# A change to a kernel

A Trainium2 kernel in raw Bass. Each change is traced through the code before it is run; then its result is given, and at the end why.

## The inputs

From the reference program:

~~~python
D_MODEL = 2048
BATCH = 1
SEQ = 256
DEPTH = 1
CHUNK = 64
MIX_WIDTH = D_MODEL
RET_HEADS = 4
RET_DIM = MIX_WIDTH // 2 // RET_HEADS
RET_WIDTH = RET_HEADS * RET_DIM
ATT_Q_HEADS = 16
ATT_KV_HEADS = 2
ATT_GROUP = ATT_Q_HEADS // ATT_KV_HEADS
ATT_DIM = (MIX_WIDTH - RET_WIDTH) // ATT_Q_HEADS
ATT_WIDTH = ATT_Q_HEADS * ATT_DIM
ATT_KV_WIDTH = ATT_KV_HEADS * ATT_DIM
WINDOW = 128
WINDOW_CHUNKS = WINDOW // CHUNK
D_FF = 5632
CONV_WIDTH = 3
RET_ROT_BASE = 10000.0
EPS = 1e-6
IN_WIDTH = 4 * RET_WIDTH + ATT_WIDTH + 2 * ATT_KV_WIDTH
N_MOD = 6
kernel_name = "hybrid_retention_swa_convglu_adaln"
_drawn_inputs = setup_inputs
def setup_inputs(seed: int = 0) -> dict:
    key = jax.random.key(seed)
    ks = jax.random.split(key, 20)
    f32 = jnp.float32
    n = lambda k, shape, s: jax.random.normal(k, shape, f32) * s
    return {
        "x": n(ks[0], (BATCH, SEQ, D_MODEL), 1.0),
        "c": n(ks[1], (BATCH, D_MODEL), 1.0),
        "w_ada": n(ks[2], (DEPTH, D_MODEL, N_MOD * D_MODEL), 0.5 * D_MODEL ** -0.5),
        "b_ada": n(ks[3], (DEPTH, N_MOD * D_MODEL), 0.02),
        "g_mix": 1.0 + n(ks[4], (DEPTH, D_MODEL), 0.05),
        "w_in": n(ks[5], (DEPTH, D_MODEL, IN_WIDTH), D_MODEL ** -0.5),
        "b_in": n(ks[6], (DEPTH, IN_WIDTH), 0.02),
        "sinks": n(ks[7], (DEPTH, ATT_Q_HEADS), 1.0),
        "w_out": n(ks[8], (DEPTH, MIX_WIDTH, D_MODEL), MIX_WIDTH ** -0.5),
        "g_ffn": 1.0 + n(ks[9], (DEPTH, D_MODEL), 0.05),
        "w_up": n(ks[10], (DEPTH, D_MODEL, 2 * D_FF), D_MODEL ** -0.5),
        "w_conv": n(ks[11], (DEPTH, CONV_WIDTH, D_FF), CONV_WIDTH ** -0.5),
        "b_conv": n(ks[12], (DEPTH, D_FF), 0.02),
        "w_down": n(ks[13], (DEPTH, D_FF, D_MODEL), D_FF ** -0.5),
        "w_final_ada": n(ks[14], (D_MODEL, 2 * D_MODEL), 0.5 * D_MODEL ** -0.5),
        "b_final_ada": n(ks[15], (2 * D_MODEL,), 0.02),
        "g_final": 1.0 + n(ks[16], (D_MODEL,), 0.05),
    }
def setup_inputs(seed=0):
    import zlib
    import numpy as np
    out = dict(_drawn_inputs(seed))
    spreads = {}
    factors = {'g_mix': 4.289, 'b_in': 6.597, 'sinks': 8.0, 'g_ffn': 3.695, 'b_conv': 8.0}
    for name, (base, spread) in spreads.items():
        noise = np.random.default_rng([zlib.crc32(name.encode()), seed]).standard_normal(out[name].shape)
        drawn = base * np.exp(spread * noise) if base else spread * noise
        out[name] = __import__('jax').numpy.asarray(drawn.astype(out[name].dtype))
    for name, factor in factors.items():
        out[name] = (out[name] * factor).astype(out[name].dtype)
    return out
~~~

## The kernel

This version passes the check below. Parts that the changes do not touch are left out, as marked.

~~~python
from contextlib import ExitStack
import numpy as np
import concourse.bass as bass
from concourse import mybir
F32 = mybir.dt.float32
F32R = mybir.dt.float32r
ALU = mybir.AluOpType
ACT = mybir.ActivationFunctionType
P = 128
D, S, FF = 2048, 256, 5632
CHUNK = 64
KT = D // P
TT = S // P
RH, RD = 4, 256
AH, AKV, AD = 16, 2, 64
FT = FF // P
EPS = 1e-6
GW = 1024
RING = 4
# ... lines 20 to 26 left out
STEP_RQB = 4 * FRONT
STEP_RK, STEP_RV, STEP_RG, STEP_WO0, STEP_WO1, STEP_UP = (STEP_RQB + KT // 2 + KT * i for i in range(6))
HEAD_BANK = (5, 6, 7, 4)
UG = FF // (GW // 2)
STEP_DN = STEP_UP + UG * KT
STEPS = STEP_DN + 2 * FT
LOOP = 8
# ... lines 34 to 39 stand in the diff
    with ctx:
        def sb(name, shape, dt=F32):
            return ctx.enter_context(nc.sbuf_tensor(name, shape, dt))
        def sem(name):
            return ctx.enter_context(nc.semaphore(name))
# ... lines 45 to 54 left out
        ident = sb("ident", [P, P])
        ones = sb("ones", [P, P])
        c_act = sb("c_act", [P, KT])
        c_pad = sb("c_pad", [P, KT, 32])
# ... lines 59 to 67 left out
        smx = sb("smx", [P, 6, 16])
        aqT = arena[:, 0:2048].rearrange("p (i s) -> p i s", s=S)
        k2 = arena[:, 2048:2560].rearrange("p (i s) -> p i s", s=S)
        av = arena[:, 2560:2816].rearrange("p (t d) -> p t d", d=P)
        cs = arena[:, 2816:3328].rearrange("p (i s) -> p i s", s=S)
        p0 = arena[:, 3328:4352].rearrange("p (h k) -> p h k", k=P)
        p1 = arena[:, 4352:6400].rearrange("p (h k) -> p h k", k=S)
# ... lines 75 to 83 left out
        avT = arena[:, 11520:11520 + S]
# ... lines 85 to 94 left out
        ps = ctx.enter_context(nc.psum_tensor("ps", [P, 8, 512], F32))
# ... lines 96 to 105 left out
        ada_in = [sem(f"ada_in{i}") for i in range(2 * RING)]
        bias_in = sem("bias_in")
        hi_ready = sem("hi_ready")
        lo_ready = sem("lo_ready")
        step_done = sem("step_done")
# ... lines 111 to 116 stand in the diff
        cact_ready = sem("cact_ready")
        ones_ready = sem("ones_ready")
# ... lines 119 to 128 left out
        aq_ready = sem("aq_ready")
        k2_ready = sem("k2_ready")
        vt_ps = sem("vt_ps")
        av_ready = sem("av_ready")
# ... lines 133 to 135 left out
        sc_ps = sem("sc_ps")
        sc_done = sem("sc_done")
        nm_ready = sem("nm_ready")
        exp_done = sem("exp_done")
        esink = sem("esink")
        p_norm = sem("p_norm")
        pt_ps = sem("pt_ps")
        pt_done = sem("pt_done")
        pt_used = sem("pt_used")
        att_ready = sem("att_ready")
# ... lines 146 to 180 left out
            return raw[:, raw_slot(step), step % 2 * GW:(step % 2 + 1) * GW]
        def raw_value(step):
# ... lines 183 to 198 stand in the diff
            return job % 4 if job < JOB_GT2 else (job - JOB_GT2) % 4
# ... lines 200 to 205 stand in the diff
        def _(sp):
            def load(chunk, src, k=2):
# ... lines 208 to 214 left out
            sp.dma_start(ident[:, :], eye[:, :]).then_inc(rows_in, 16)
# ... lines 216 to 288 left out
            sp.dma_start(g_fin, g_final.rearrange("(a n) -> a n", a=1).broadcast_to([P, D])).then_inc(gfin_in, 16)
# ... lines 290 to 298 left out
        def _(pool):
# ... lines 300 to 302 left out
            def column(job):
                if job < JOB_SH2:
                    return job * 512
                part = {JOB_SH2: 3 * D, JOB_SC2: 4 * D, JOB_GT1: 2 * D, JOB_GT2: 5 * D, JOB_FSC: D, JOB_FSH: 0}
                return part[job - job % 2] + (job % 2) * GW
            def start_acc(job):
                a, col = acc[:, acc_of(job), :], column(job)
                before = [j for j in range(job) if acc_of(j) == acc_of(job)]
                if before and before[-1] < JOB_GT1:
                    pool.wait_ge(ada_red, before[-1] + 1)
                elif before:
# ... lines 314 to 323 stand in the diff
                    pool.dma_start(a[0:1, :], b_final_ada[col:col + GW].rearrange("(a n) -> a n", a=1)).then_inc(bias_in, 16)
            def load_unit(job, k, slot):
                col, dst = column(job), ada_of_slot(slot).rearrange("p (a n) -> p a n", a=1)
                if job < JOB_SH2:
                    src = ada_2k[:, bass.ds(k, 1), :, col:col + 512]
                    dst = dst.rearrange("p a (s n) -> p a s n", s=2)
                else:
                    src = (ada_k if job < JOB_FSC else fin_k)[:, bass.ds(k, 1), col:col + GW]
                pool.dma_start(dst, src).then_inc(ada_in[slot], 16)
            def eight_units(job, turn):
                for i in range(2 * RING):
                    if i % 2 == 0 and (job or turn):
                        pool.wait_ge(ada_pe, turn * RING + (PAIRS * job - RING + i // 2 + 1))
# ... lines 337 to 347 stand in the diff
            nc.gpsimd.memset(pick[:, :], 0.0).then_inc(ones_ready, 1)
            pool.wait_ge(ones_ready, 2)
            for j in range(4):
                nc.gpsimd.memset(pick[32 * j:32 * (j + 1), j % 2:j % 2 + 1], 1.0).then_inc(ones_ready, 1)
            pool.wait_ge(ones_ready, 6)
# ... lines 353 to 374 stand in the diff
                act.wait_ge(raw_in[raw_slot(step)], raw_value(step))
                if step >= RING:
                    act.wait_ge(step_done, step - RING + 1)
                nc.scalar.activation(whi[:, step % RING, :], raw_of(step), ACT.Copy).then_inc(hi_ready, 1)
            def hi_turn(i, step0, steps):
# ... lines 380 to 382 left out
                nc.scalar.activation(whi[:, i % RING, :], raw_of(step0 + i),
                                     ACT.Copy).then_inc(hi_ready, 1)
# ... lines 385 to 387 left out
            def modulate(k, kind, src, tmp_base, h_base):
                if k >= 2:
                    act.wait_ge(hlo_ready, h_base + k - 1)
                nc.scalar.activation(mod_tmp[:, k % 2, :], src, ACT.Identity, scale=mod_col[:, kind, k:k + 1],
                                     bias=mod_col[:, kind + 1, k:k + 1]).then_inc(tmp_ready, 1)
                act.wait_ge(tmp_ready, tmp_base + k + 1)
                nc.scalar.activation(hhi[:, k, :], mod_tmp[:, k % 2, :], ACT.Copy).then_inc(hhi_ready, 1)
# ... lines 395 to 422 left out
            def queries():
                act.wait_ge(step_done, AQ_STEPS[-1] + 1)
                for i in range(8):
                    nc.scalar.activation(aqT[:, i, :], ps[:, i // 2, (i % 2) * S:(i % 2 + 1) * S], ACT.Identity,
                                         bias=conv_col2[:, 2 * FT + i:2 * FT + i + 1]).then_inc(aq_ready, 1)
# ... lines 428 to 433 left out
            def key_heads():
                act.wait_ge(step_done, STEP_RQB)
                for head in range(AKV):
                    src = slice(AD * head, AD * (head + 1))
                    for half in range(2):
                        nc.scalar.activation(k2[AD * half:AD * (half + 1), head, :], ps[src, 4, 0:S], ACT.Identity,
                                             bias=conv_col2[src, 2 * FT + 8:2 * FT + 9]).then_inc(k2_ready, 1)
                nc.scalar.activation(avT, ps[:, 4, S:2 * S], ACT.Identity,
                                     bias=conv_col2[:, 2 * FT + 9:2 * FT + 10]).then_inc(k2_ready, 1)
            def exps(batch, part):
                act.wait_ge(nm_ready, 2 * batch + 2)
                for i in range(8 * part, 8 * part + 8):
                    pt = (p0, p1)[i % 2][:, i // 2, :]
                    nc.scalar.activation(pt, pt, ACT.Exp, bias=smx[:, 2, i:i + 1], scale=AD ** -0.5,
# ... lines 448 to 456 stand in the diff
                if n >= 2:
                    act.wait_ge(pt_used, n - 1)
                nc.scalar.activation(pT[:, h % 2, :], ps[:, h % 2, 0:320], ACT.Copy).then_inc(pt_done, 1)
# ... lines 460 to 467 left out
            def mix_hi(b):
                act.wait_ge(mixt_ps, b + 1)
                nc.scalar.activation(hhi[:, 2 * b:2 * b + 2, :].rearrange("p k s -> p (k s)"), ps[:, 4 + b, :],
                                     ACT.Copy).then_inc(hhi_ready, 1)
            for p in range(STEP_WO0 - STEP_RQB):
# ... lines 473 to 475 left out
                elif p == 2:
                    key_heads()
                elif p == 3:
                    retention_in(RQA_STEPS[-1] + 1, qT, 0, rq_raw, range(2))
                elif p == 10:
                    retention_in(STEP_RK, qT, 0, rq_raw, range(2, RH))
                elif p in (11, 12):
                    exps(0, p - 11)
                elif p == 26:
# ... lines 485 to 490 stand in the diff
                    probs_out(0, p - 16)
# ... lines 492 to 499 left out
                if 51 <= p < 55:
                    i = p - 51
                    act.wait_ge(att_ready, 2 * i + 2)
# ... lines 503 to 597 left out
        def _(dve):
            links = [0]
            def link(ins):
                links[0] += 1
                ins.then_inc(dve_link, 1)
                dve.wait_ge(dve_link, links[0])
# ... lines 604 to 611 left out
            def ada_row(a, w, c_col):
                nc.vector.scalar_tensor_tensor(a, w, c_col, a, ALU.mult, ALU.add).then_inc(ada_acc, 1)
            def ada(job, k):
# ... lines 615 to 637 stand in the diff
                        ins = nc.vector.tensor_copy(dst, src)
# ... lines 639 to 645 stand in the diff
            def h_lo(k, base):
                dve.wait_ge(hhi_ready, base + k + 1)
                return nc.vector.tensor_tensor(hlo[:, k, :], mod_tmp[:, k % 2, :], hhi[:, k, :],
                                               ALU.subtract).then_inc(hlo_ready, 1)
            def rstd_of(dst, src, n):
                link(nc.vector.tensor_scalar(dst, src, 1.0 / n, EPS, ALU.mult, ALU.add))
                nc.vector.reciprocal(dst, dst).then_inc(var_ready, 1)
            dve.wait_ge(ssq_ready, 2)
            rstd_of(rstd[:, 0:2], ssq[:, 0:2], D)
            dve.wait_ge(rstd_ready, 1)
            for t in range(TT):
                nc.vector.tensor_scalar(xn1[:, t, :], xb[:, t, :], rstd[:, t:t + 1], None, ALU.mult).then_inc(xn_ready, 1)
# ... lines 658 to 663 left out
            for dst, col, count in ((g_col[:, :, :].rearrange("p i k -> p (i k)"), 0, 2 * KT), (conv_col[:, :], 32, 2 * FT),
                                    (conv_col2[:, :], 128, 2 * FT + 10),
                                    (rqk_col[:, :, :].rearrange("p e h -> p (e h)"), 256, 16)):
# ... lines 667 to 673 stand in the diff
                pe_rows(job)
                mod_cols(job, 7, 8 * job)
# ... lines 676 to 679 left out
                    if job == 3 and i > 3:
                        unit(i - 4)
# ... lines 682 to 688 stand in the diff
                if i == 0:
                    dve.wait_ge(raw_done, 2 * RH)
# ... lines 691 to 693 left out
                    ins = nc.vector.tensor_tensor(rot_tmp[:, 0], od, sin, ALU.mult)
                elif i == 1:
                    ins = nc.vector.tensor_tensor(rot_tmp[:, 1], ev, sin, ALU.mult)
                elif i == 2:
                    dve.wait_ge(rot_done, n + 2)
                    ins = nc.vector.tensor_tensor(ev, ev, cos, ALU.mult)
                elif i == 3:
                    ins = nc.vector.tensor_tensor(od, od, cos, ALU.mult)
                elif i == 4:
                    dve.wait_ge(rot_done, n + 3)
                    ins = nc.vector.tensor_tensor(ev, ev, rot_tmp[:, 0], ALU.subtract)
                else:
                    dve.wait_ge(rot_done, n + 4)
                    ins = nc.vector.tensor_tensor(od, od, rot_tmp[:, 1], ALU.add)
                ins.then_inc(rot_done, 1)
            def scores_out(batch, i):
# ... lines 710 to 716 stand in the diff
                sk = sink_b[:, 8 * batch:8 * batch + 8].rearrange("p (h a) -> p h a", a=1).broadcast_to([P, 8, 2])
                def pair(r):
                    return smx[:, r, :].rearrange("p (h a) -> p h a", a=2)
# ... lines 720 to 740 stand in the diff
            for p in range(STEP_WO0 - STEP_RQB):
# ... lines 742 to 754 stand in the diff
                    for i in range(3 * (p - 25), min(3 * (p - 24), 16)):
                        scores_out(1, i)
                    if p == 30:
# ... lines 758 to 771 stand in the diff
                    t = p - 42
                    for b in range(2):
                        nc.vector.tensor_tensor(v_sb[:, t, b * 512:(b + 1) * 512], ps[:, 4 + 2 * t + b, :],
                                                gate[:, b * 512:(b + 1) * 512], ALU.add).then_inc(v_ready, 1)
                elif p in (47, 49, 51, 53):
# ... lines 777 to 779 left out
                    nc.vector.tensor_tensor(sT[:, h, :], ps[:, 4 + h, 0:384], dec[:, h, :], ALU.mult).then_inc(st_ready, 1)
# ... lines 781 to 785 left out
            for i in range(KT):
                lo(STEP_WO0 + i)
                if i == 2:
                    dve.wait_ge(step_done, STEP_WO0)
                    for n in range(4):
                        t, b = n // 2, n % 2
                        nc.vector.tensor_tensor(g_sb[:, t, b * 512:(b + 1) * 512], ps[:, n, :],
                                                gate[:, GW + b * 512:GW + (b + 1) * 512], ALU.add).then_inc(g_raw, 1)
# ... lines 794 to 796 left out
                elif i in (5, 6):
                    dve.wait_ge(rstd_ready, 2)
                    dve.wait_ge(g_ready, 2)
                    for n in range(4 * (i - 5), 4 * (i - 5) + 4):
                        h, t = n // 2, n % 2
                        g = g_sb[:, t, h * RD:(h + 1) * RD]
                        nc.vector.scalar_tensor_tensor(g, ps[:, 4 + h, t * RD:(t + 1) * RD], rstd[:, n:n + 1], g,
                                                       ALU.mult, ALU.mult).then_inc(mix_ready, 1)
# ... lines 805 to 810 left out
                for _ in range(units_at(STEP_WO0 - STEP_RQB + i)):
                    unit(units)
                    units += 1
            def residual(n, bank0, part, gt_base, res_tmp):
                t, b = (n % 4) // 2, 2 * (n // 4) + n % 2
                dve.wait_ge(gt_ready, gt_base + b + 1)
                link(nc.vector.tensor_tensor(res_tmp, ps[:, bank0 + n % 4, :], gate[:, b * 512:(b + 1) * 512], ALU.mult))
                xs = xb[:, t, b * 512:(b + 1) * 512]
                nc.vector.tensor_tensor(xs, xs, res_tmp, ALU.add).then_inc(part, 1)
                dve.wait_ge(part, n + 1)
            dve.wait_ge(x_again, 16)
            for i in range(KT):
# ... lines 823 to 829 stand in the diff
                lo(step)
            for n in range(4, 8):
                dve.wait_ge(*((out_ps, n - 3) if n < 7 else (step_done, STEP_UP)))
                residual(n, 4, x1_part, 0, res1_tmp)
            def total_rstd(done):
                dve.wait_ge(done, 8)
                s = ssq[:, 8:16].rearrange("p (g t b) -> p t g b", g=2, t=2)
                half = ssq[:, 0:4].rearrange("p (t b) -> p t b", t=2)
                link(nc.vector.tensor_tensor(half, s[:, :, 0, :], s[:, :, 1, :], ALU.add))
                link(nc.vector.tensor_tensor(rstd[:, 0:2].rearrange("p (t b) -> p t b", b=1), half[:, :, 0:1], half[:, :, 1:2],
                                             ALU.add))
# ... lines 841 to 845 left out
            for b in range(4):
                cb = slice(b * 512, (b + 1) * 512)
                nc.vector.tensor_scalar(xn[:, 0, cb], xb[:, 0, cb], rstd[:, 0:1], None, ALU.mult).then_inc(xn2_dve, 1)
# ... lines 849 to 933 left out
            for t in range(TT):
                for q in range(2):
# ... lines 936 to 941 left out
                    else:
                        link(nc.vector.scalar_tensor_tensor(xs, xs, rstd[:, t:t + 1], g_fin[:, GW:D], ALU.mult, ALU.mult))
                        nc.vector.tensor_tensor(blocks, blocks, ps[:, 2:4, :], ALU.add).then_inc(y_ready, 1)
        @block.tensor
        def _(pe):
# ... lines 947 to 950 left out
            def columns(slot, k, start, bank_of, cols=None, order=range(4), free=None):
                for b in order:
                    if free and free[b]:
                        pe.wait_ge(*free[b])
                    for m in (2 * b, 2 * b + 1):
                        c0 = cols(m) if cols else slice(m * P, (m + 1) * P)
                        last = passes(bank_of(b)[:, (m % 2) * S:(m % 2 + 1) * S],
                                      (whi[:, slot, c0], wlo[:, slot, c0]), (hhi[:, k, :], hlo[:, k, :]),
                                      start and m % 2 == 0, True)
                last.then_inc(step_done, 1)
            def tokens(slot, k, start, bank0, order=range(4), free=None, final=False):
                for n in order:
# ... lines 963 to 965 left out
                    ts, cb = slice(t * P, (t + 1) * P), slice(b * 512, (b + 1) * 512)
                    last = passes(ps[:, bank0 + n, :], (hhi[:, k, ts], hlo[:, k, ts]),
                                  (whi[:, slot, cb], wlo[:, slot, cb]), start, True)
                    if final and n < 3:
# ... lines 970 to 980 stand in the diff
            def sum_rows(job, bank0, done):
                pe.wait_ge(ada_acc, rows_before(job + 1))
                for b in range(2):
# ... lines 984 to 998 stand in the diff
            pe.wait_ge(cact_ready, 2)
            for n in range(4):
                ada_pair(0, n)
            pe.wait_ge(rows_in, 16 * 9)
            pe.wait_ge(xn_ready, TT)
            for k in range(KT):
                if k == 14:
                    pe.wait_ge(xt_even, 1)
                for t in range(TT):
                    c0 = (k % 2) * S + t * P
                    last = nc.tensor.transpose(ps[:, x_bank(k // 2), c0:c0 + P], xn1[:, t, k * P:(k + 1) * P], ident[:, :])
                if k % 2:
                    last.then_inc(xt_ps, 1)
            pe.wait_ge(xt_even, 4)
            pe.wait_ge(xt_odd, 4)
            for col, n, src in ((0, 2 * KT, rows[0:2 * KT, 0, 0:P]), (32, 2 * FT, rows[0:2 * FT, 1, 0:P]),
                                (128, 2 * FT + 10, rows[0:2 * FT + 10, 2, 0:P]), (256, 8, rows[0:8, 3, 0:RD:2]),
                                (264, 8, rows[0:8, 3, 1:RD:2])):
                nc.tensor.transpose(ps[:, 4, col:col + n], src, ident[0:n, 0:n]).then_inc(cols_ps, 1)
            def keys_values(n):
                pe.wait_ge(lo_ready, AK_STEPS[n] + 1)
                slot = AK_STEPS[n] % RING
                for i in range(AK_TILES):
                    k, c0 = AK_TILES * n + i, i * AKV_W
                    for part in range(2):
                        c = slice(c0 + part * P, c0 + (part + 1) * P)
                        last = passes(ps[:, 4, part * S:(part + 1) * S], (whi[:, slot, c], wlo[:, slot, c]),
# ... lines 1026 to 1032 left out
            def two_heads(step, k0, heads, free=None):
                pe.wait_ge(lo_ready, step + 1)
                slot = step % RING
                for h in heads:
                    if free and h == heads[-1]:
                        pe.wait_ge(*free)
                    for kk in range(2):
                        for e in range(2):
                            first = kk * (GW // 2) + (h - heads[0]) * RD
                            c = slice(first + e, first + RD, 2)
                            last = passes(ps[:, HEAD_BANK[h], e * S:(e + 1) * S], (whi[:, slot, c], wlo[:, slot, c]),
# ... lines 1044 to 1050 left out
            for job in range(4):
# ... lines 1052 to 1062 left out
                if job < 3:
                    ada_pair(job + 1, 2)
                att_queries(k + 2)
                if job < 3:
                    ada_pair(job + 1, 3)
                att_queries(k + 3)
                if job < 3:
                    for n in range(4, 8):
                        ada_pair(job + 1, n)
                two_heads(RQA_STEPS[2 * job + 1], k + 2, (0, 1))
# ... lines 1073 to 1089 stand in the diff
                nc.tensor.matmul(o[:, P:2 * P], v1, pr[:, 192:320], start=False, stop=False, skip_group_check=True)
                last = nc.tensor.matmul(o[:, P:P + 64], v0, pr[:, P:192], start=False, stop=True, skip_group_check=True)
                last.then_inc(pt_used, 1)
            def att_head(batch, h):
                n = 8 * batch + h
                if h < 8:
                    pe.wait_ge(p_norm, 16 * batch + 2 * h + 2)
                    if h >= 2:
                        pe.wait_ge(pt_done, n - 1)
                    bank = ps[:, h % 2, :]
                    nc.tensor.transpose(bank[:, 0:P], p0[:, h, :], ident[:, :])
                    nc.tensor.transpose(bank[:, P:192], p1[0:64, h, 0:P], ident[0:64, 0:64])
                    nc.tensor.transpose(bank[:, 192:320], p1[:, h, P:2 * P], ident[:, :]).then_inc(pt_ps, 1)
                if h:
                    att_values(batch, h - 1)
            def ret_scores(h):
                for m, cols in ((0, slice(0, S)), (1, slice(P, S))):
                    o = ps[:, 4 + h, m * S:m * S + cols.stop - cols.start]
                    for e in range(2):
                        last = nc.tensor.matmul(o, kT[:, h, e, m * P:(m + 1) * P], qT[:, h, e, cols],
                                                start=m == 0 and e == 0, stop=e == 1, skip_group_check=True)
                last.then_inc(st_ps, 1)
            def ret_values(h):
# ... lines 1113 to 1116 left out
                nc.tensor.matmul(o[:, RD:2 * RD], sT[:, h, P:2 * P], v0, start=False, stop=False, skip_group_check=True)
                nc.tensor.matmul(o[:, RD:2 * RD], sT[:, h, S:S + P], v1, start=False, stop=True, skip_group_check=True)\
# ... lines 1119 to 1129 stand in the diff
                    pe.wait_ge(lo_ready, step + 1)
                    if step < STEP_RV:
                        columns(step % RING, k, k == 0, lambda b: ps[:, HEAD_BANK[b], :], split_dims, order, freed.get(step))
                    elif step < STEP_RG:
# ... lines 1134 to 1149 stand in the diff
                    if p == 22:
                        pe.wait_ge(att_ready, 4)
                    for i in range(3 * (p - 22), min(3 * (p - 21), 16)):
                        att_scores(1, i)
                elif 34 <= p < 39:
# ... lines 1155 to 1163 stand in the diff
                        pe.wait_ge(v_ready, 4)
                    ret_scores((p - 44) // 2)
                elif p in (49, 51, 53, 55):
                    ret_values((p - 49) // 2)
            for i in range(KT):
# ... lines 1169 to 1172 left out
                if i in (5, 6):
                    for b in (2 * (i - 5), 2 * (i - 5) + 1):
                        pe.wait_ge(mix_ready, 2 * b + 2)
                        for j in range(4):
                            k, t = 2 * b + j // 2, j % 2
                            last = nc.tensor.transpose(ps[:, 4 + b, j * P:(j + 1) * P], g_sb[:, t, k * P:(k + 1) * P],
                                                       ident[:, :])
                        last.then_inc(mixt_ps, 1)
# ... lines 1181 to 1190 left out
            def x_tiles(k0):
# ... lines 1192 to 1196 left out
                for k in (k0, k0 + 1):
                    for t in range(TT):
                        c0 = (k % 2) * S + t * P
                        last = nc.tensor.transpose(ps[:, (k // 2) % 4, c0:c0 + P], xn[:, t, k * P:(k + 1) * P], ident[:, :])
# ... lines 1201 to 1274 left out
~~~

## The check

Each version is built for the chip and then run in the instruction-level simulator with its race detector on. The run must end, and the outputs must be finite and agree with the reference within bounds. A version can fail by a data race, a semaphore race, a deadlock, NaN or inf, wrong values, a read of memory that it has not written, or a refusal by the build. The simulator fills memory that was never written with NaN and refuses most reads of bytes that still belong to an earlier tile.

## Change 1, to the kernel above

~~~diff
--- before.py
+++ after.py
@@ -34,6 +34,10 @@
 ADA_PAIRS = 4
 JOB_SH2, JOB_SC2, JOB_GT1, JOB_GT2, JOB_FSC, JOB_FSH = 4, 6, 8, 10, 12, 14
 JOBS = 16
+JOB_DVE = JOB_SH2 + 1
+MIXED = [(JOB_DVE + n // KT, n % KT, False) if i < 4 else (JOB_SH2, 2 * g + i - 4, True)
+         for g in range(KT // 2) for i, n in enumerate([4 * g, 4 * g + 1, 4 * g + 2, 4 * g + 3, 0, 0])]
+PAIR_AT = [4 * n + 1 for n in range(KT // 2)]
 def build(nc, x, c, w_ada, b_ada, g_mix, w_in, b_in, sinks, w_out, g_ffn, w_up, w_conv, b_conv,
           w_down, w_final_ada, b_final_ada, g_final, rot, decay, masks, eye, out):
     ctx = ExitStack()
@@ -111,6 +115,8 @@
         acc_zero = sem("acc_zero")
         ada_acc = sem("ada_acc")
         ada_pe = sem("ada_pe")
+        ada_rows = sem("ada_rows")
+        den_ready = sem("den_ready")
         pad_zero = sem("pad_zero")
         ada_red = sem("ada_red")
         mod_ready = sem("mod_ready")
@@ -183,16 +189,22 @@
             chunks = range(raw_slot(step), step // 2 + 1, RING)
             return sum(32 if STEP_UP <= 2 * chunk < STEP_DN or 2 * chunk < STEP_RQB else 16 for chunk in chunks)
         def rows_before(job):
-            return job if type(job) is int and job < JOB_SH2 else KT * job - 15 * JOB_SH2
+            return KT * job - KT * JOB_DVE
         def bias_value(job):
-            return 32 * (job + 1) if type(job) is int and job < JOB_SH2 else 16 * job + 16 * (JOB_SH2 + 1)
+            return 32 * (job + 1) if type(job) is int and job <= JOB_SH2 else 16 * job + 16 * (JOB_DVE + 1)
         PAIRS = KT // 2
+        def mixed_at(job, k):
+            return [(j, n) for j, n, _ in MIXED].index((job, k))
         def ada_slot(job, k):
-            return k % (2 * RING) if job < JOB_SH2 else k % RING
+            return k % (2 * RING) if job < JOB_SH2 else mixed_at(job, k) % RING if job <= JOB_SC2 else k % RING
         def ada_of_slot(slot):
             return ada_raw[:, slot, :] if slot < RING else ada_more[slot - RING]
         def ada_value(job, k):
-            return 16 * (2 * job + k // 8 + 1) if job < JOB_SH2 else 16 * (4 * job - 8 + k // RING + 1)
+            if job < JOB_SH2:
+                return 16 * (2 * job + k // 8 + 1)
+            if job <= JOB_SC2:
+                return 16 * (2 * JOB_SH2 + mixed_at(job, k) // RING + 1)
+            return 16 * (4 * job - 8 + k // RING + 1)
         def x_bank(b):
             return (0, 1, 2, 3, 4, 5, 6, 0)[b]
         def acc_of(job):
@@ -200,6 +212,8 @@
         def mod_parts(job):
             if job < JOB_SH2:
                 return [(1, 4 * job, 4, slice(0, 8, 2)), (0, 4 * job, 4, slice(1, 8, 2))]
+            if job == JOB_SH2:
+                return [(3, 0, 4, slice(0, 8, 2)), (3, 4, 4, slice(1, 8, 2))]
             return [(3 if job < JOB_SC2 else 2, 8 * (job % 2), 8, slice(0, 8))]
         H_ATT, H_RET, H_UP, H_ACT = KT, KT + 4, KT + 8, 2 * KT + 8
         @block.sync
@@ -314,10 +328,10 @@
                     pool.wait_ge(gt_ps, 2 * (before[-1] - JOB_GT1 + 1))
                 nc.gpsimd.memset(a, 0.0).then_inc(acc_zero, 1)
                 pool.wait_ge(acc_zero, job + 1)
-                if job < JOB_SH2:
+                if job <= JOB_SH2:
                     for j in range(2):
-                        pool.dma_start(a[32 * j:32 * j + 1, 0:512], b_ada[0:1, j * D + col:j * D + col + 512])\
-                            .then_inc(bias_in, 16)
+                        first = col + j * (D if job < JOB_SH2 else 512)
+                        pool.dma_start(a[32 * j:32 * j + 1, 0:512], b_ada[0:1, first:first + 512]).then_inc(bias_in, 16)
                 elif job < JOB_FSC:
                     pool.dma_start(a[0:1, :], b_ada[0:1, col:col + GW]).then_inc(bias_in, 16)
                 else:
@@ -337,11 +351,19 @@
                     load_unit(job, turn * 8 + i, i)
             def four_units(job, turn):
                 for i in range(RING):
-                    if job == JOB_SH2 and type(turn) is int:
-                        pool.wait_ge(ada_pe, PAIRS * JOB_SH2 - RING + i // 2 + 1)
+                    pool.wait_ge(ada_acc, turn * RING + (rows_before(job) - RING + i + 1))
+                    load_unit(job, turn * RING + i, i)
+            def mixed_units():
+                for u, (job, k, _) in enumerate(MIXED):
+                    if u < RING:
+                        pool.wait_ge(ada_pe, PAIRS * JOB_SH2 - RING + u // 2 + 1)
                     else:
-                        pool.wait_ge(ada_acc, turn * RING + (rows_before(job) - RING + i + 1))
-                    load_unit(job, turn * RING + i, i)
+                        job0, k0, on_pe = MIXED[u - RING]
+                        if on_pe:
+                            pool.wait_ge(ada_pe, PAIRS * JOB_SH2 + k0 // 2 + 1)
+                        else:
+                            pool.wait_ge(ada_acc, rows_before(job0) + k0 + 1)
+                    load_unit(job, k, u % RING)
             nc.gpsimd.memset(c_pad[:, :, :], 0.0).then_inc(pad_zero, 1)
             start_acc(0)
             nc.gpsimd.memset(ones[:, :], 1.0).then_inc(ones_ready, 1)
@@ -353,22 +375,28 @@
             def next_acc(job):
                 pool.wait_ge(bias_in, bias_value(job))
                 start_acc(job + 1)
-            early = (0, 1, 2, 4, 5, 6, 8)
-            for job in range(JOBS):
-                if job in (0, JOB_SH2):
-                    (four_units if job else eight_units)(job, 0)
-                if job in early:
+            eight_units(0, 0)
+            next_acc(0)
+            eight_units(0, 1)
+            for job in range(1, JOB_SH2):
+                next_acc(job)
+                with pool.Fori(0, 2) as turn:
+                    eight_units(job, turn)
+                if job == JOB_SH2 - 1:
+                    next_acc(JOB_SH2)
+                    next_acc(JOB_DVE)
+            mixed_units()
+            for job in range(JOB_SC2, JOBS - 1):
+                early = job in (JOB_SC2, JOB_GT1)
+                if early:
                     next_acc(job)
-                if job == 0:
-                    eight_units(0, 1)
-                elif job < JOB_SH2:
-                    with pool.Fori(0, 2) as turn:
-                        eight_units(job, turn)
-                else:
-                    with pool.Fori(1 if job == JOB_SH2 else 0, KT // RING) as turn:
+                if job > JOB_SC2:
+                    with pool.Fori(0, KT // RING) as turn:
                         four_units(job, turn)
-                if job not in early and job < JOBS - 1:
+                if not early:
                     next_acc(job)
+            with pool.Fori(0, KT // RING) as turn:
+                four_units(JOBS - 1, turn)
         @block.scalar
         def _(act):
             def hi(step):
@@ -448,9 +476,14 @@
                                          accum_out=smx[:, 3, i:i + 1]).then_inc(exp_done, 1)
                 if part:
                     nc.scalar.activation(smx[:, 4, :], smx[:, 4, :], ACT.Exp).then_inc(esink, 1)
+            def normalise(batch, part):
+                act.wait_ge(den_ready, batch + 1)
+                for i in range(4 * part, 4 * part + 4):
+                    pt = (p0, p1)[i % 2][:, i // 2, :]
+                    nc.scalar.activation(pt, pt, ACT.Copy, scale=smx[:, 5, i:i + 1]).then_inc(p_norm, 1)
             def att_tile(n):
                 act.wait_ge(pt_used, 2 * n + 2)
-                nc.scalar.activation(aqT[:, n, :], ps[:, 2 + n % 2, 0:S], ACT.Copy).then_inc(att_ready, 1)
+                nc.scalar.activation(aqT[:, n, :], ps[:, 2, (n % 2) * S:(n % 2 + 1) * S], ACT.Copy).then_inc(att_ready, 1)
             def probs_out(batch, h):
                 n = 8 * batch + h
                 act.wait_ge(pt_ps, n + 1)
@@ -485,6 +518,10 @@
                     retention_in(STEP_RV, kT, 1, rk_raw)
                 elif p in (32, 33):
                     exps(1, p - 32)
+                elif 13 <= p < 17:
+                    normalise(0, p - 13)
+                elif 34 <= p < 38:
+                    normalise(1, p - 34)
                 elif p == 41:
                     act.dma_start(dec, decay[:, :, :]).then_inc(dec_in, 16)
                 if 16 <= p < 24:
@@ -615,23 +652,24 @@
                 if k == 0:
                     dve.wait_ge(bias_in, bias_value(job))
                 dve.wait_ge(ada_in[ada_slot(job, k)], ada_value(job, k))
-                dve.wait_ge(ada_acc, rows_before(job) + k)
+                if rows_before(job) + k:
+                    dve.wait_ge(ada_acc, rows_before(job) + k)
                 ada_row(acc[:, acc_of(job), :], ada_of_slot(ada_slot(job, k)), c_act[:, k:k + 1])
             def pe_rows(job):
                 dve.wait_ge(bias_in, bias_value(job))
                 dve.wait_ge(ada_pe, PAIRS * (job + 1))
                 a = acc[:, acc_of(job), 0:512]
-                nc.vector.tensor_tensor(a, ps[:, 7, :], a, ALU.add).then_inc(ada_acc, 1)
+                nc.vector.tensor_tensor(a, ps[:, 7 if job < JOB_SH2 else 3, :], a, ALU.add).then_inc(ada_rows, 1)
             def ada_turn(job, buf, turn, i):
                 if i == 0:
-                    dve.wait_ge(bias_in, job * 16 + 16 * (JOB_SH2 + 1))
-                dve.wait_ge(ada_in[i], job * 64 + turn * 16 + ada_value(JOB_SH2, 0) - 64 * JOB_SH2)
+                    dve.wait_ge(bias_in, bias_value(job))
+                dve.wait_ge(ada_in[i], job * 64 + turn * 16 + ada_value(JOB_GT2, 0) - 64 * JOB_GT2)
                 dve.wait_ge(ada_acc, rows_before(job) + turn * RING + i)
                 ada_row(acc[:, bass.ds(buf, 1), :], ada_raw[:, i:i + 1, :], c_act[:, bass.ds(turn * RING + i, 1)])
             def mod_cols(job, bank, col0):
                 dve.wait_ge(ada_red, job + 1)
                 parts = mod_parts(job)
-                for kind, k, count, cols in parts:
+                for n, (kind, k, count, cols) in enumerate(parts):
                     src = ps[:, bank, col0:col0 + 8][:, cols]
                     dst = mod_col[:, kind, k:k + count]
                     if kind % 2:
@@ -639,7 +677,7 @@
                     else:
                         ins = nc.vector.scalar_tensor_tensor(dst, src, 1.0, g_col[:, kind // 2, k:k + count],
                                                              ALU.add, ALU.mult)
-                    if kind == parts[-1][0]:
+                    if n == len(parts) - 1:
                         ins.then_inc(mod_ready, 1)
                     else:
                         link(ins)
@@ -667,7 +705,7 @@
                 nc.vector.tensor_copy(dst, ps[:, 4, col:col + count]).then_inc(cols_ready, 1)
             dve.wait_ge(cols_ready, 4)
             def unit(n):
-                ada(4 + n // KT, n % KT)
+                ada(JOB_DVE + n // KT, n % KT)
             for step in range(3):
                 lo(step)
             for job in range(4):
@@ -682,7 +720,7 @@
             def values_out():
                 dve.wait_ge(const_in, 16 * 2)
                 dve.wait_ge(vt_ps, 1)
-                nc.vector.tensor_copy(av.rearrange("p t d -> p (t d)"), ps[:, 3, 0:2 * P]).then_inc(av_ready, 1)
+                nc.vector.tensor_copy(av.rearrange("p t d -> p (t d)"), ps[:, 2, 0:2 * P]).then_inc(av_ready, 1)
             def rotate(dst, raw_done, n, i):
                 ev, od = dst[:, :, 0, :], dst[:, :, 1, :]
                 cos, sin = (cs[:, j:j + 1, :].broadcast_to([P, RH, S]) for j in range(2))
@@ -710,7 +748,7 @@
                 t, n = i % 2, 16 * batch + i
                 dve.wait_ge(sc_ps, n + 1)
                 pt, mk = ((p0, mask[:, 0:P]), (p1, mask[:, P:P + S]))[t]
-                nc.vector.tensor_tensor_reduce(pt[:, i // 2, :], ps[:, i % 4, 0:(1 + t) * P], mk, 1.0, -3e38,
+                nc.vector.tensor_tensor_reduce(pt[:, i // 2, :], ps[:, i // 2 % 3, t * S:t * S + (1 + t) * P], mk, 1.0, -3e38,
                                                ALU.add, ALU.max, smx[:, 0, i:i + 1]).then_inc(sc_done, 1)
             def maxima(batch):
                 dve.wait_ge(sc_done, 16 * batch + 16)
@@ -720,21 +758,17 @@
                 link(nc.vector.scalar_tensor_tensor(pair(1), pair(0), AD ** -0.5, sk, ALU.mult, ALU.max))
                 nc.vector.tensor_scalar(smx[:, 2, :], smx[:, 1, :], -1.0, None, ALU.mult).then_inc(nm_ready, 1)
                 nc.vector.tensor_tensor(pair(4), sk, pair(1), ALU.subtract).then_inc(nm_ready, 1)
-            def normalise(batch, part):
-                if part == 0:
-                    dve.wait_ge(exp_done, 16 * batch + 16)
-                    dve.wait_ge(esink, batch + 1)
-                    link(nc.vector.tensor_tensor(smx[:, 5, :], smx[:, 3, :], smx[:, 4, :], ALU.add))
-                    link(nc.vector.reciprocal(smx[:, 5, :], smx[:, 5, :]))
-                for i in range(4 * part, 4 * part + 4):
-                    pt = (p0, p1)[i % 2][:, i // 2, :]
-                    nc.vector.tensor_scalar(pt, pt, smx[:, 5, i:i + 1], None, ALU.mult).then_inc(p_norm, 1)
+            def denominators(batch):
+                dve.wait_ge(exp_done, 16 * batch + 16)
+                dve.wait_ge(esink, batch + 1)
+                link(nc.vector.tensor_tensor(smx[:, 5, :], smx[:, 3, :], smx[:, 4, :], ALU.add))
+                nc.vector.reciprocal(smx[:, 5, :], smx[:, 5, :]).then_inc(den_ready, 1)
             def att_lo(i):
                 dve.wait_ge(hhi_ready, H_ATT + i + 1)
                 nc.vector.tensor_tensor(hlo[:, 8 + 2 * i:10 + 2 * i, :], aqT[:, 2 * i:2 * i + 2, :],
                                         hhi[:, 8 + 2 * i:10 + 2 * i, :], ALU.subtract).then_inc(hlo_ready, 1)
-            none_at = (11, 30, 31, 33, 41, 42, 43, 59, 66, 71)
-            two_at = (2, 13, 16, 18, 21, 34, 35, 36, 37, 38, 39, 40, 44, 45, 46, 50)
+            none_at = (7, 11, 24, 26, 30, 32, 33, 42, 45, 52, 57, 59, 63, 65, 68, 70, 71)
+            two_at = (0, 17, 25, 34, 35, 37)
             units = 3
             def units_at(p):
                 return 0 if p in none_at else 2 if p in two_at else 1
@@ -742,13 +776,15 @@
                 lo(STEP_RQB + p)
                 if p == 4:
                     values_out()
-                if 4 <= p < 10:
-                    for i in range(3 * (p - 4), min(3 * (p - 3), 16)):
+                if p == PAIR_AT[-1] + 3:
+                    pe_rows(JOB_SH2)
+                if 5 <= p < 11:
+                    for i in range(3 * (p - 5), min(3 * (p - 4), 16)):
                         scores_out(0, i)
-                    if p == 9:
+                    if p == 10:
                         maxima(0)
-                elif 13 <= p < 17:
-                    normalise(0, p - 13)
+                elif p == 13:
+                    denominators(0)
                 elif 17 <= p < 23:
                     rotate(qT, rq_raw, 0, p - 17)
                 elif 25 <= p < 31:
@@ -758,14 +794,13 @@
                         maxima(1)
                 elif p in (31, 32, 33):
                     rotate(kT, rk_raw, 6, p - 31)
-                elif 34 <= p < 38:
-                    normalise(1, p - 34)
+                elif p == 34:
+                    denominators(1)
                 elif p in (38, 39, 40):
                     rotate(kT, rk_raw, 6, p - 35)
                 elif p == 41:
-                    dve.wait_ge(ada_red, 6)
-                    mod_cols(4, 0, 0)
-                    mod_cols(5, 0, 8)
+                    mod_cols(JOB_SH2, 3, 0)
+                    mod_cols(JOB_DVE, 3, 8)
                 elif p in (42, 43):
                     dve.wait_ge(rot_done, 12)
                     dve.wait_ge(step_done, STEP_RG)
@@ -823,7 +858,7 @@
                 lo(STEP_WO1 + i)
                 if i in (4, 6, 8, 10):
                     residual((i - 4) // 2, 0, x1_part, 0, res1_tmp)
-                if units < 6 * KT:
+                if units < 5 * KT:
                     unit(units)
                     units += 1
             for step in range(STEP_UP, STEP_UP + 3):
@@ -970,11 +1005,14 @@
                         last.then_inc(out_ps, 1)
                 last.then_inc(step_done, 1)
             def sum_columns(job, bank, col0):
-                pe.wait_ge(ada_acc, rows_before(job + 1))
-                for i in range(4 if job < JOB_SH2 else 0):
+                if job <= JOB_SH2:
+                    pe.wait_ge(ada_rows, job + 1)
+                else:
+                    pe.wait_ge(ada_acc, rows_before(job + 1))
+                for i in range(4 if job <= JOB_SH2 else 0):
                     last = nc.tensor.matmul(ps[:, bank, col0 + 2 * i:col0 + 2 * i + 2],
                                             acc[:, acc_of(job), i * P:(i + 1) * P], pick[:, :], start=True, stop=True)
-                for i in range(0 if job < JOB_SH2 else 8):
+                for i in range(0 if job <= JOB_SH2 else 8):
                     last = nc.tensor.matmul(ps[:, bank, col0 + i:col0 + i + 1], acc[:, acc_of(job), i * P:(i + 1) * P],
                                             ones[:, 0:1], start=True, stop=True)
                 last.then_inc(ada_red, 1)
@@ -984,15 +1022,19 @@
                     nc.tensor.matmul(ps[:, bank0 + b, :], ones[:, :], acc[:, acc_of(job), b * 512:(b + 1) * 512],
                                      start=True, stop=True).then_inc(done, 1)
             def ada_pair(job, n):
-                if job and n == 0:
-                    pe.wait_ge(mod_ready, job)
+                if n == 0:
+                    if job == JOB_SH2:
+                        pe.wait_ge(aq_ready, 8)
+                    elif job:
+                        pe.wait_ge(mod_ready, job)
+                bank = 7 if job < JOB_SH2 else 3
                 for j in range(2):
                     k = 2 * n + j
                     slot = ada_slot(job, k)
                     pe.wait_ge(ada_in[slot], ada_value(job, k))
                     for b in range(2):
                         row = 32 * (2 * j + b)
-                        last = nc.tensor.matmul(ps[row:row + 32, 7, :], c_pad[:, k, :],
+                        last = nc.tensor.matmul(ps[row:row + 32, bank, :], c_pad[:, k, :],
                                                 ada_of_slot(slot)[:, b * 512:(b + 1) * 512],
                                                 start=n == 0, stop=True, skip_group_check=True)
                 last.then_inc(ada_pe, 1)
@@ -1073,17 +1115,18 @@
             keys_values(3)
             def att_scores(batch, i):
                 n, h, t = 16 * batch + i, i // 2, i % 2
-                if i >= 4:
-                    pe.wait_ge(sc_done, n - 3)
+                if i >= 6:
+                    pe.wait_ge(sc_done, n - 5)
                 half = slice(AD * (h % 2), AD * (h % 2 + 1))
-                nc.tensor.matmul(ps[:, i % 4, 0:(1 + t) * P], aqT[half, 4 * batch + h // 2, t * P:(t + 1) * P],
+                nc.tensor.matmul(ps[:, i // 2 % 3, t * S:t * S + (1 + t) * P], aqT[half, 4 * batch + h // 2, t * P:(t + 1) * P],
                                  k2[half, batch, 0:(1 + t) * P], start=True, stop=True).then_inc(sc_ps, 1)
             def att_values(batch, h):
                 n = 8 * batch + h
                 pe.wait_ge(pt_done, n + 1)
                 if h % 2 == 0 and h >= 4:
                     pe.wait_ge(att_ready, n // 2 - 1)
-                o = ps[AD * (h % 2):AD * (h % 2 + 1), 2 + (h // 2) % 2, :]
+                half = (h // 2) % 2 * S
+                o = ps[AD * (h % 2):AD * (h % 2 + 1), 2, half:half + S]
                 v0, v1 = (av[:, t, AD * batch:AD * (batch + 1)] for t in range(TT))
                 pr = pT[:, h % 2, :]
                 nc.tensor.matmul(o[:, 0:P], v0, pr[:, 0:P], start=True, stop=True, skip_group_check=True)
@@ -1119,11 +1162,11 @@
                     .then_inc(o_ps, 1)
             freed = {STEP_RK: [(rq_raw, 2 * h + 2) for h in range(RH)],
                      STEP_RV: [(rk_raw, 2 * HEAD_BANK.index(4 + n) + 2) for n in range(4)],
-                     STEP_RG: [(mod_ready, 6), (pt_done, 16), (att_ready, 7), (att_ready, 8)]}
+                     STEP_RG: [(pt_done, 15), (pt_done, 16), (att_ready, 8), (mod_ready, 6)]}
             pe.wait_ge(mod_ready, 4)
             for p in range(STEP_WO0 - STEP_RQB):
                 step, k = STEP_RQB + p, (p - KT // 2) % KT
-                order = (1, 2, 3, 0) if step in (STEP_RV, STEP_RG) else range(4)
+                order = (1, 2, 3, 0) if step == STEP_RV else range(4)
                 if step < STEP_RK:
                     two_heads(step, 2 * p, (2, 3), None if p else (k2_ready, 5))
                 else:
@@ -1134,16 +1177,19 @@
                         tokens(step % RING, k, k == 0, 4, order, freed.get(step))
                     else:
                         tokens(step % RING, (8 + k) % KT, k == 0, 0, order, freed.get(step))
-                if 1 <= p < 7:
+                if p in PAIR_AT:
+                    ada_pair(JOB_SH2, PAIR_AT.index(p))
+                if 1 <= p < 8:
                     if p == 1:
                         pe.wait_ge(aq_ready, 8)
                         for t in range(TT):
-                            last = nc.tensor.transpose(ps[:, 3, t * P:(t + 1) * P], avT[:, t * P:(t + 1) * P], ident[:, :])
+                            last = nc.tensor.transpose(ps[:, 2, t * P:(t + 1) * P], avT[:, t * P:(t + 1) * P], ident[:, :])
                         last.then_inc(vt_ps, 1)
                     if p == 2:
                         pe.wait_ge(av_ready, 1)
-                    for i in range(3 * (p - 1), min(3 * p, 16)):
-                        att_scores(0, i)
+                    for i in range(3 * (p - 2), min(3 * (p - 1), 16)):
+                        if p > 1:
+                            att_scores(0, i)
                 elif 13 <= p < 22:
                     att_head(0, p - 13)
                 elif 22 <= p < 28:
@@ -1155,9 +1201,8 @@
                     for h in range(2 * (p - 34), min(2 * (p - 33), 9)):
                         att_head(1, h)
                 elif p == 39:
-                    pe.wait_ge(pt_done, 15)
-                    sum_columns(4, 0, 0)
-                    sum_columns(5, 0, 8)
+                    sum_columns(JOB_SH2, 3, 0)
+                    sum_columns(JOB_DVE, 3, 8)
                 elif p in (44, 46, 48, 50):
                     if p == 44:
                         pe.wait_ge(rot_done, 12)
~~~

### Trace

1. Hunks in order.
- Constants: `JOB_DVE` = 5, the `MIXED` list of 48 loads, `PAIR_AT` = 1, 5, ..., 29.
- Semaphores `ada_rows` and `den_ready` are added.
- `rows_before`, `bias_value`, `ada_slot`, `ada_value` and `mod_parts` are renumbered, because job 4 moves to TensorE.
- `start_acc`: job 4 gets two bias rows of 512.
- Pool: `four_units` loses its special case, `mixed_units` is new, and the job loop is rewritten.
- ScalarE: `normalise` is added, and `att_tile` reads halves of bank 2.
- DVE: `pe_rows` uses bank 3 for job 4 and increments `ada_rows`. `mod_cols` changes its last-part test. Units start at job 5, `values_out` reads bank 2, scores lie two to a bank, and `denominators` and the unit schedule are new. At p == 41 the wait on `ada_red` 6 is gone.
- TensorE: `sum_columns`, `ada_pair`, `att_scores`, `att_values`, `freed`, the order of `STEP_RG`, and the sums at p == 39 in bank 3.

2. Bias and accumulators. Jobs 0 to 4 issue two bias DMAs each, so `bias_value(4)` = 160, job 5 gives 16*5+96 = 176 and job 6 gives 192. `start_acc` runs for 1, 2, 3 and 4 through the `next_acc(job)` calls, then for 5 and 6. Job 4 waits `ada_red` 1, job 5 waits 2 and job 6 waits 3. The counts agree.

3. Layout of job 4. `row = 32 * (2 * j + b)` puts columns 0..511 in rows 0 and 64, and columns 512..1023 in rows 32 and 96. `pick` column 0 sums quadrants 0 and 2, column 1 sums quadrants 1 and 3. `first = col + j * 512` places the bias in rows 0 and 32. `mod_parts(4)` sends even results to k 0..3 and odd ones to k 4..7, and job 5 covers 8..15. The values are right.

4. Row counts. `rows_before(5)` = 0, (6) = 16, (7) = 32. The `if rows_before(job) + k` test drops only the zero wait. `ada_rows` reaches 5 with `pe_rows(JOB_SH2)` at p = 32, and PE asks for 5 at p = 39.

5. DVE unit total: 3 before the loop, then 72 trips minus 17 in `none_at` plus 6 in `two_at` gives 64, and 16 more give 80 = 5*16. That covers jobs 5 to 9, after which `ada_turn` starts at job 10. `ada_in` values: 48 mixed loads are 12 per slot, reaching 16*(8+12) = 320. Job 7 starts at 16*(28-8+0+1) = 336. Numbering closes.

6. Can the mixed ring lock up? Unit 6 is g = 1, i = 2, u = 8, slot 0. Its load waits for u = 4, pair 0, at PE p = 1. Units 0..4 are done by p = 0, unit 5 is at p = 1 and unit 6 at p = 2. Pair 0's own loads u = 4 and 5 wait for units 0 and 1. In the middle, unit 4g+2 is never earlier than p = 4g-2, while pair g-1 is at 4g-3. No cycle appears.

7. Handoff from the mixed ring to job 7. For g = 7, the entries u = 42..47 are units 28, 29, 30, 31 and job 4's k = 14, 15. With `u % RING`, unit 30 (u = 44) sits in slot 0, unit 31 (u = 45) in slot 1, and the pair in slots 2 and 3. Next, `four_units(7, turn)` at turn 0 waits `turn * RING + (rows_before(job) - RING + i + 1)` = 32-4+i+1 = 29, 30, 31, 32. Does 29 protect slot 0? Its last reader is unit 30, whose completion makes `ada_acc` 31.

8. Is there a stronger earlier Pool wait? u = 46 waits for u = 42, unit 28, which is 29. u = 47 waits for unit 29, which is 30. `next_acc(6)` waits `bias_in` 192, and `start_acc(7)` waits `ada_red` 4, both unrelated to unit 30. Pool therefore knows only `ada_acc` >= 30 when `load_unit(7, 0, 0)` overwrites slot 0.

9. Place this on the schedule. Before p = 24, 3+24+2-2 = 27 units are done. p = 24 has none, p = 25 runs 27 and 28, p = 26 none, p = 27 runs 29, p = 28 runs 30, p = 29 runs 31. After p = 27 Pool may issue the new slot 0 load while unit 30 is still to read that slot a step later. Slot 1 is let go at 30 although unit 31 needs 32.
Slots 2 and 3 are let go at 31 and 32 with no wait on `ada_pe` 40, so PE's pair 7 at p = 29 is unordered too. The old load of u = 44 and the new one are also unordered by completion, since only unit 30 waits for the first. The Trainium skill's DMA page says that two DMAs through the same engine are not ordered, and that two in flight sharing a semaphore can fill each other's wait. This is an unordered write against a read and another write.

10. The removed `dve.wait_ge(ada_red, 6)`. PE at p = 39 does `sum_columns(JOB_SH2, 3, 0)`, reaching `ada_red` 5, then `sum_columns(JOB_DVE, 3, 8)` in the same bank, gated only by `ada_acc` 16, met long before. DVE at p = 41 does `mod_cols(JOB_SH2, 3, 0)` after `ada_red` 5. Before p = 41 DVE has done 43 units, all of jobs 5 to 7, so no unit wait carries `ada_red` 6. The body of `lo` is not printed, but the printed hi-side wait (`step_done`, step - 3) reaches only p = 37. The PSUM page gives DVE read against TensorE write in one bank and quadrant as a collision, even at disjoint columns.

11. Scores. Bank `i // 2 % 3` holds i and i+1 at columns 0 and 256. `scores_out` for i = 0 needs `sc_ps` 1, while PE writes i = 1 into bank 0 without any wait. `att_scores` waits `sc_done` only from i = 6. The same kind of bank overlap therefore occurs from the first pair. `att_tile` on ScalarE reads one half of bank 2 and later heads write the other half, each after a wait on `pt_done`.

12. ScalarE `normalise`: `den_ready` batch+1 follows the linked sum and the reciprocal, and `exp_done` precedes it. `Copy` with a per-partition scale is an ordinary ACTIVATE. `freed` for `STEP_RG` names banks 0 to 3 in order, and `mod_ready` 6 does not depend on that step's completion. These close.

13. Weighing. The arithmetic of job 4 and the liveness of the ring hold. The unordered overwrite of `ada_raw` slots at the handoff exists on every schedule as a missing order, and the bank 0 score overlap comes earlier. Both are data races. A semaphore race on `ada_in` is the nearest rival, and wrong values would only follow from these. The forecast is a data race.

Verdict before the run: it fails with a data race (chance of passing: 4 in 100).

### Result

The version failed with a data race.

~~~text
PsumBankConflict: PSUM bank conflict (core 0): DVE READ(ps) and the earlier PE WRITE(ps) both use PSUM bank 0, partitions 0-31, and nothing orders them: the earlier instruction is PE instruction #933 and engine DVE is only synchronized with PE instructions through #932.
Prior Instruction I-6265 :  PE Matmult out=[dt.float32@ps_set+256:[[4096, 128], [1, 256]]] in=[dt.float32@arena_set+2048:[[12288, 64], [1, 256]], dt.float32@arena_set+128:[[12288, 64], [1, 128]]] start_tensor_calc=True stop_tensor_calc=True tile_size=(64, 128) tile_position=(0, 0)  update:S[sc_ps]++1
Current Instruction I-3122 : DVE TENSOR_TENSOR_REDUCE_ADD_MAX wait:S[sc_ps]>=1 out=[dt.float32@arena_set+3328:[[12288, 128], [1, 128]], dt.float32@smx_set:[[96, 128], [1, 1]]] in=[dt.float32@ps_set:[[4096, 128], [1, 128]], dt.float32@arena_set+10496:[[12288, 128], [1, 128]], -300000000000000000000000000000000000000, 1] isa_opcode=174 verify=True op_name=TENSOR_TENSOR_REDUCE_ADD_MAX rd1_en=True subdim=0 shape=CustomDveShape.TTSS imm2=0.0 row=1 perf_max=0 stateful=False 
~~~

## Trying a fix

Step 11 found it: the I-6265 write at ps+256 is score 1 in bank 0, and I-3122 reads score 0 there after `sc_ps` 1. Whole-bank waits are needed both ways. Steps 7 to 9's handoff and step 10's sums are mended too; step 11's bank 2 halves get an earlier `att_ready` wait.

~~~diff
--- before.py
+++ after.py
@@ -387,4 +387,6 @@
                     next_acc(JOB_DVE)
             mixed_units()
+            pool.wait_ge(ada_acc, rows_before(JOB_SC2 + 1))
+            pool.wait_ge(ada_pe, PAIRS * (JOB_SH2 + 1))
             for job in range(JOB_SC2, JOBS - 1):
                 early = job in (JOB_SC2, JOB_GT1)
@@ -747,5 +749,5 @@
             def scores_out(batch, i):
                 t, n = i % 2, 16 * batch + i
-                dve.wait_ge(sc_ps, n + 1)
+                dve.wait_ge(sc_ps, n + 2 - t)
                 pt, mk = ((p0, mask[:, 0:P]), (p1, mask[:, P:P + S]))[t]
                 nc.vector.tensor_tensor_reduce(pt[:, i // 2, :], ps[:, i // 2 % 3, t * S:t * S + (1 + t) * P], mk, 1.0, -3e38,
@@ -800,4 +802,5 @@
                     rotate(kT, rk_raw, 6, p - 35)
                 elif p == 41:
+                    dve.wait_ge(ada_red, JOB_DVE + 1)
                     mod_cols(JOB_SH2, 3, 0)
                     mod_cols(JOB_DVE, 3, 8)
@@ -1117,5 +1120,5 @@
                 n, h, t = 16 * batch + i, i // 2, i % 2
                 if i >= 6:
-                    pe.wait_ge(sc_done, n - 5)
+                    pe.wait_ge(sc_done, n - 4 - t)
                 half = slice(AD * (h % 2), AD * (h % 2 + 1))
                 nc.tensor.matmul(ps[:, i // 2 % 3, t * S:t * S + (1 + t) * P], aqT[half, 4 * batch + h // 2, t * P:(t + 1) * P],
@@ -1124,6 +1127,6 @@
                 n = 8 * batch + h
                 pe.wait_ge(pt_done, n + 1)
-                if h % 2 == 0 and h >= 4:
-                    pe.wait_ge(att_ready, n // 2 - 1)
+                if h % 2 == 0 and h >= 2:
+                    pe.wait_ge(att_ready, n // 2)
                 half = (h // 2) % 2 * S
                 o = ps[AD * (h % 2):AD * (h % 2 + 1), 2, half:half + S]
~~~

DVE reads a score bank only after both its scores, and TensorE refills it only after both reads; the printed schedules form no cycle. Pool waits for `ada_acc` 32 and `ada_pe` 40, and DVE for `ada_red` 6. The main risk is a deadlock: the calls of `att_tile` are not printed, and tile n must now precede `probs_out` of head 2n+4. A lag of two or three steps satisfies that, so a pass is likelier than not. Chance of passing: 76 in 100.

The patched version passed the check.

The run confirms that the patched version passes and that the unprinted `att_tile` calls, where they stand, give no deadlock; it does not show that their lag was guessed rightly. The version was not run on a chip. The waits cure the score fault. Job 7's first load now waits for all four slots, more than its own needs. The two Pool waits also stand before `next_acc(6)`, so they hold back the memset and the bias of job 7's accumulator, which do not need them. No run tested the hunks alone.

## Why change 1 failed

The rule comes from the PSUM page: two engines on one bank and quadrant need an order, whatever their columns. Before the change `i % 4` gave neighbouring scores different banks, and `sc_done` at `n - 3` freed each bank from its only reader.

A chip is exposed too. The page measured a TensorE write against a VectorE read there, disjoint columns included: error 1004 and mostly wrong read data. Whether this kernel's timing overlaps was not run on a chip.

The trace in hindsight. The forecast was right. Step 11 decided it, naming score 1's write to bank 0 against the read of score 0, the exact pair in the message.

Recounted and agreeing: 64 and 80 units; `ada_in` 320 then 336; slot 0 released at `ada_acc` 29 with its last reader at 31; `ada_red` reaching 5 then 6.

The message settles only the score pair. The faults named in steps 7 to 10 are missing orders in the printed code, whose failure was not run. The patched version supplies them: waits for `ada_acc` 32 and `ada_pe` 40 before the loads of job 7 (steps 7 to 9), and `dve.wait_ge(ada_red, JOB_DVE + 1)` before step 10's reads.

Step 10 touched the unprinted body of `lo`, and said so.

To carry over. When a change packs two results into one PSUM bank and they share a quadrant, recount the waits: every read must be ordered against every write by another engine, in one direction or the other. Here the reader waits for the last write of the pair, and the next writer for the last read of the pair; a second write that waits for the read of the first result would be ordered too. Disjoint columns give no protection between engines.
